# A change to a kernel

A Trainium2 kernel in Tile. Each change is traced through the code before it is run; then its result is given, and at the end why.

## The inputs

From the reference program:

~~~python
D_MODEL = 1024
BATCH = 1
SEQ = 512
DEPTH = 2
CHUNK = 64
EPS = 1e-6
NEG_INF = -1e30
N_BRANCH = 3
BR_WIDTH = 512
SGU_BLOCK = 128
SGU_GROUPS = 8
SGU_GROUP_DIM = BR_WIDTH // SGU_GROUPS
MLA_HEADS = 8
MLA_NOPE = 64
MLA_ROPE = 32
MLA_V = 64
MLA_QK = MLA_NOPE + MLA_ROPE
MLA_Q_RANK = 256
MLA_KV_RANK = 128
ROPE_BASE = 10000.0
Q_BLOCK = 128
CA_HEADS = 8
CA_HEAD_DIM = BR_WIDTH // CA_HEADS
LEFT_CHUNKS = 8
BAND = (LEFT_CHUNKS + 1) * CHUNK
REL_CLIP = 128
IN_WIDTHS = (BR_WIDTH, BR_WIDTH, BR_WIDTH,
             MLA_Q_RANK, MLA_KV_RANK, MLA_ROPE, BR_WIDTH,
             BR_WIDTH, BR_WIDTH, BR_WIDTH, BR_WIDTH,
             N_BRANCH * D_MODEL)
D_IN = sum(IN_WIDTHS)
kernel_name = "hybrid_sgu_mla_chunkattn_streaming"
_drawn_inputs = setup_inputs
def setup_inputs(seed: int = 0) -> dict:
    key = jax.random.key(seed)
    ks = jax.random.split(key, 16)
    f32 = jnp.float32
    L, D = DEPTH, D_MODEL
    nrm = lambda k, shape, s: jax.random.normal(k, shape, f32) * s
    return {
        "x": jax.random.normal(ks[0], (BATCH, SEQ, D), f32),
        "w_in": nrm(ks[1], (L, D, D_IN), D ** -0.5),
        "pre_g": 1.0 + nrm(ks[2], (L, D), 0.1),
        "post_g": 1.0 + nrm(ks[3], (L, D), 0.1),
        "sgu_ln_g": 1.0 + nrm(ks[4], (L, BR_WIDTH), 0.1),
        "sgu_ln_b": nrm(ks[5], (L, BR_WIDTH), 0.02),
        "sgu_w": nrm(ks[6], (L, SGU_GROUPS, SGU_BLOCK, SGU_BLOCK), SGU_BLOCK ** -0.5),
        "sgu_b": 1.0 + nrm(ks[7], (L, SGU_GROUPS, SGU_BLOCK), 0.1),
        "mla_q_norm_g": 1.0 + nrm(ks[8], (L, MLA_Q_RANK), 0.1),
        "mla_kv_norm_g": 1.0 + nrm(ks[9], (L, MLA_KV_RANK), 0.1),
        "mla_w_uq": nrm(ks[10], (L, MLA_Q_RANK, MLA_HEADS * MLA_QK), MLA_Q_RANK ** -0.5),
        "mla_w_ukv": nrm(ks[11], (L, MLA_KV_RANK, MLA_HEADS * (MLA_NOPE + MLA_V)), MLA_KV_RANK ** -0.5),
        "ca_rel_bias": nrm(ks[12], (L, CA_HEADS, 2 * REL_CLIP + 1), 0.5),
        "w_branch": nrm(ks[13], (L, N_BRANCH, BR_WIDTH, D), BR_WIDTH ** -0.5),
        "gate_b": nrm(ks[14], (L, N_BRANCH, D), 0.1),
        "w_out": nrm(ks[15], (L, D, D), D ** -0.5),
    }
def setup_inputs(seed=0):
    import zlib
    import numpy as np
    out = dict(_drawn_inputs(seed))
    spreads = {}
    factors = {'sgu_ln_b': 4.672, 'mla_q_norm_g': 4.733, 'mla_kv_norm_g': 2.946}
    for name, (base, spread) in spreads.items():
        noise = np.random.default_rng([zlib.crc32(name.encode()), seed]).standard_normal(out[name].shape)
        drawn = base * np.exp(spread * noise) if base else spread * noise
        out[name] = __import__('jax').numpy.asarray(drawn.astype(out[name].dtype))
    for name, factor in factors.items():
        out[name] = (out[name] * factor).astype(out[name].dtype)
    return out
~~~

## The kernel

This version passes the check below. Parts that the changes do not touch are left out, as marked.

~~~python
from contextlib import ExitStack
import concourse.bass as bass
import concourse.tile as tile
from concourse import bass_utils, mybir
from concourse.masks import make_identity
from concourse._compat import with_exitstack
F32 = mybir.dt.float32
F32R = mybir.dt.float32r
AF = mybir.ActivationFunctionType
ALU = mybir.AluOpType
AX = mybir.AxisListType
PSUM = bass.MemoryType.PSUM
P = 128
L = 2
D = 1024
S = 512
KT = D // P
TB = S // P
BW = 512
BT = BW // P
H = 8
QK = 96
NOPE = 64
ROPE = 32
HALF = ROPE // 2
# ... lines 26 to 58 stand in the diff
    x1 = dr.tile([S, D], F32, name="x1")
    ZB = 3 * PTS + 2 * P
# ... lines 61 to 72 stand in the diff
            e = g_ if cnt[0] % 2 == 0 else v_
        e.tensor_tensor(out=lo[:, :cols], in0=raw[:, :cols], in1=f32(hi[:, :cols]), op=ALU.subtract)
        return hi, lo
    def mm3(ps, lh, ll, rh, rl, start, stop):
        t_.matmul(out=ps, lhsT=lh, rhs=rh, start=start, stop=False)
        t_.matmul(out=ps, lhsT=lh, rhs=rl, start=False, stop=False)
        t_.matmul(out=ps, lhsT=ll, rhs=rh, start=False, stop=stop)
    def main():
# ... lines 81 to 129 stand in the diff
        ps = main()
        tbs = slice(tb * P, (tb + 1) * P)
        for j, (hi, lo) in enumerate(pieces):
            for kk in range(2):
                kt = 2 * j + kk
                mm3(ps[:, :n], A_h[:, kt, tbs], A_l[:, kt, tbs],
                    hi[:, kk * n:(kk + 1) * n], lo[:, kk * n:(kk + 1) * n], kt == 0, kt == KT - 1)
        return ps
    def fm_unit(src, done):
        hi, lo = split_w(src, 1024)
        ps = main()
        for kt in range(KT):
            mm3(ps, hi[:, kt * P:(kt + 1) * P], lo[:, kt * P:(kt + 1) * P],
                A_h[:, kt, :], A_l[:, kt, :], kt == 0, kt == KT - 1)
            if kt == KT // 2 - 1:
                yield 2.56
        done(ps)
        yield 2.56
# ... lines 148 to 162 stand in the diff
            ths = []
            def tanh(ps):
                th = tmp_t()
                s_.activation(out=th, in_=ps, func=AF.Tanh, scale=0.5,
                              bias=c["gbh"][:, i * KT + m:i * KT + m + 1])
                ths.append(th)
            yield from fm_unit(wgate[l, i * KT + m], tanh)
            th = ths[0]
            if m % 2 == 0:
                brw = split_w(wbr[l, i, m // 2], 1024)
            pb = main()
            o = (m % 2) * BW
            for kt in range(BT):
                mm3(pb, brw[0][:, o + kt * P:o + (kt + 1) * P], brw[1][:, o + kt * P:o + (kt + 1) * P],
                    ys[kt][0], ys[kt][1], kt == 0, kt == BT - 1)
            if i == 0:
                v_.scalar_tensor_tensor(out=mrg[:, m, :], in0=th, scalar=1.0, in1=pb, op0=ALU.add, op1=ALU.mult)
            else:
                v_.scalar_tensor_tensor(out=th, in0=th, scalar=1.0, in1=pb, op0=ALU.add, op1=ALU.mult)
# ... lines 182 to 190 stand in the diff
        for tb in range(TB):
            ps = tm_unit(pv, BW, tb)
            st = sm.tile([P, 6], F32, name="bst", tag="bst")
            v_.bn_stats(out=st, in_=ps)
            mv = sm.tile([P, 2], F32, name="bmv", tag="bmv")
            v_.bn_aggr(out=mv, in_=st)
            ve = sm.tile([P, 1], F32, name="bve", tag="bve")
            g_.tensor_scalar(out=ve, in0=mv[:, 1:2], scalar1=EPS, scalar2=None, op0=ALU.add)
            r = sm.tile([P, 1], F32, name="br", tag="br")
            g_.tensor_tensor(out=r, in0=ve, in1=mhalf[:, 0:1], op=ALU.pow)
            vn = tmp_t()
# ... lines 202 to 247 stand in the diff
    def ca_qk(l, kind, p, qk):
        hi, lo = qtile("qh"), qtile("ql")
        qk[(kind, p)] = (hi, lo)
        def done(ps):
            if kind == 0:
                s_.activation(out=hi, in_=ps, func=AF.Copy, scale=0.125)
                v_.scalar_tensor_tensor(out=lo, in0=ps, scalar=0.125, in1=f32(hi), op0=ALU.mult, op1=ALU.subtract)
            else:
                split_ps(hi, lo, ps)
# ... lines 257 to 263 stand in the diff
        nn = max(n, 256)
        ps = pss.tile([P, S], F32, name="ps_s", tag="ps_s")
        qs = slice(qb * P, (qb + 1) * P)
        mm3(ps[:, :nn], qh[:, qs], ql[:, qs], kh[:, :nn], kl[:, :nn], True, True)
        return ps, n
    def norm_p(pp, n, se):
        rc = sm.tile([P, 1], F32, name="rc", tag="rc")
        v_.reciprocal(out=rc, in_=se)
        v_.tensor_scalar(out=pp[:, :n], in0=pp[:, :n], scalar1=rc, scalar2=None, op0=ALU.mult)
    def turn_p(pp, qb):
        n = (qb + 1) * P
        pt = tpsum()
        for kb in range(qb + 1):
            t_.transpose(pt[:, kb * P:(kb + 1) * P], pp[:, kb * P:(kb + 1) * P], ident)
        src = pt[:, :n].rearrange("p (k q) -> p k q", k=qb + 1)
        def dst(T):
            b = T[:, qb * P:(qb + 1) * P]
            return bass.AP(b.tensor, b.offset, [list(b.ap[0]), [PTS, qb + 1], [1, P]])
        s_.copy(out=dst(PT_h), in_=src)
        v_.tensor_tensor(out=dst(PT_l), in0=src, in1=f32(dst(PT_h)), op=ALU.subtract)
    def av(h):
        po = pso.tile([P, S], F32, name="po", tag="po")
        for kb in range(TB):
            q0 = min(kb, 2) * P
            n = S - q0
            o = kb * PTS + q0
            lv = vt[:, kb, h * P:(h + 1) * P]
            t_.matmul(out=po[:, q0:], lhsT=lv, rhs=PT_h[:, o:o + n], start=kb == 0, stop=False)
            t_.matmul(out=po[:, q0:], lhsT=lv, rhs=PT_l[:, o:o + n], start=False, stop=kb == TB - 1)
        return po
    def add_halves(po, yo, j):
# ... lines 295 to 302 stand in the diff
        return y
    def split_v(tb, hs, ps_v, nh):
        dv = vt[:, tb, hs * P:(hs + nh) * P].rearrange("p (h s c) -> p h s c", s=2, c=64)
        s_.copy(out=dv[:, :, 0, :], in_=ps_v)
        v_.tensor_tensor(out=dv[:, :, 1, :], in0=ps_v, in1=f32(dv[:, :, 0, :]), op=ALU.subtract)
    def ca_v(l):
        pc = [split_w(wtm[l, 3, j], 1024, False) for j in range(4)]
        for tb in range(TB):
            ps = tm_unit(pc, BW, tb)
# ... lines 312 to 318 stand in the diff
    def ca_p(h, qb, q, k, bias):
        b0 = (h % 2) * 64
        bs = slice(b0, b0 + 64)
        ps, n = scores(q[0][bs], q[1][bs], k[0][bs], k[1][bs], qb)
        pp = p_t(qb)
        mx = sm.tile([P, 1], F32, name="mx", tag="mx")
        v_.tensor_tensor_reduce(out=pp[:, :n], in0=ps[:, :n], in1=bias[:, S - n:S], scale=1.0, scalar=-3e38,
                                op0=ALU.add, op1=ALU.max, accum_out=mx)
        nm = sm.tile([P, 1], F32, name="nm", tag="nm")
        g_.tensor_scalar(out=nm, in0=mx, scalar1=-1.0, scalar2=None, op0=ALU.mult)
        se = sm.tile([P, 1], F32, name="se", tag="se")
        s_.activation(out=pp[:, :n], in_=pp[:, :n], func=AF.Exp, bias=nm, accum_out=se)
        norm_p(pp, n, se)
        return pp
    def mla_p(qb, q, k):
        sc = QK ** -0.5
        ps, n = scores(q[0][0:QK], q[1][0:QK], k[0][0:QK], k[1][0:QK], qb)
        v_.memset(ps[0:64, n - 64:n], NEG)
        nm = sm.tile([P, 1], F32, name="nm", tag="nm")
        v_.tensor_reduce(out=nm, in_=ps[:, :n], axis=AX.X, op=ALU.max, negate=True)
        ns = sm.tile([P, 1], F32, name="mx", tag="mx")
        g_.tensor_scalar(out=ns, in0=nm, scalar1=sc, scalar2=None, op0=ALU.mult)
        pp = p_t(qb)
        se = sm.tile([P, 1], F32, name="se", tag="se")
        s_.activation(out=pp[:, :n], in_=ps[:, :n], func=AF.Exp, bias=ns, scale=sc, accum_out=se)
        norm_p(pp, n, se)
        return pp
    def rope(e, x1_, x2_, cs, sn, view):
        ts = [tmp_t(), tmp_t()]
        tv = [view(ts[i // 2][:, (i % 2) * 256:(i % 2) * 256 + 256]) for i in range(4)]
        e.tensor_tensor(out=tv[0], in0=x1_, in1=cs, op=ALU.mult)
        e.tensor_tensor(out=tv[1], in0=x2_, in1=sn, op=ALU.mult)
        e.tensor_tensor(out=tv[2], in0=x1_, in1=sn, op=ALU.mult)
# ... lines 352 to 358 stand in the diff
        for tb in range(TB):
            ps = tm_unit(pc, 416, tb)
            ss = sm.tile([P, 4], F32, name="ss", tag="ss")
            j = tmp_t()
# ... lines 363 to 370 stand in the diff
            yield 4.2
        rope(g_, krp[:, :, 0:HALF], krp[:, :, HALF:ROPE], cos, sin,
             lambda t: t[:, 0:64].rearrange("p (a b) -> p a b", b=HALF))
    def mla_c(c, st):
        ct = []
        for k in range(3):
# ... lines 377 to 383 stand in the diff
            ct.append(y)
            yield 0.3
        st["ct"] = ct
    def mla_up(l, hh, st):
        ct, krp = st["ct"], st["krp"]
        qh, ql = split_w(wuq[l, hh], 768, False)
        kh, kl = split_w(wukv[l, hh], 512, False)
        st["v", hh] = (kh, kl)
        st["k"] = []
        for tb in range(TB):
            tbs = slice(tb * P, (tb + 1) * P)
            ps = main()
            for kt in range(2):
                mm3(ps[:, 0:384], ct[kt][0][:, tbs], ct[kt][1][:, tbs],
                    qh[:, kt * 384:(kt + 1) * 384], ql[:, kt * 384:(kt + 1) * 384], kt == 0, kt == 1)
# ... lines 399 to 405 stand in the diff
            st["k"].append(kt_)
            yield 1.3
        qv = YT[:, :, 0:384].rearrange("p t (h c) -> p t h c", c=QK)
        sh = [P, TB, 4, HALF]
        rope(v_, qv[:, :, :, NOPE:NOPE + HALF], qv[:, :, :, NOPE + HALF:QK],
             cos.unsqueeze(2).broadcast_to(sh), sin.unsqueeze(2).broadcast_to(sh),
# ... lines 412 to 424 stand in the diff
        for tb in range(TB):
            t_.transpose(pt[0:QK, tb * P:(tb + 1) * P], src[tb][:, hl * QK:(hl + 1) * QK], ident)
        hi, lo = qtile("qh"), qtile("ql")
        split_ps(hi[0:QK], lo[0:QK], pt[0:QK])
        return hi, lo
    def run(gen):
        r = None
        for r in gen:
            pass
# ... lines 434 to 609 stand in the diff
    x = np.asarray(i['x'])
    w = np.asarray(i['w_in'])
    def tm(a, n):
        K = a.shape[1]
        return a.reshape(L, K // 256, 2, P, n).transpose(0, 1, 3, 2, 4).reshape(L, K // 256, P, 2 * n)
    def fm(a):
        K, M = a.shape[1:]
        return a.reshape(L, K // P, P, M // P, P).transpose(0, 3, 2, 1, 4).reshape(L, M // P, P, K)
    r = {'x': x.reshape(S, D)}
    r['wtm'] = np.stack([tm(w[:, :, a:a + 512], 512) for a in (512, 0, 1024, 3488)], 1)
    r['wqd'] = tm(w[:, :, 1536:1952], 416)
    r['wfm'] = fm(np.concatenate([w[:, :, a:a + 512] for a in (2464, 2976, 4000, 1952)], 2))
    r['wgate'] = fm(w[:, :, 4512:])
    uq = np.asarray(i['mla_w_uq'])
    r['wuq'] = np.stack([tm(uq[:, :, h * 384:(h + 1) * 384], 384)[:, 0] for h in range(2)], 1)
    ukv = np.asarray(i['mla_w_ukv'])
    r['wukv'] = ukv.reshape(L, P, 2, 4, 2, 64).transpose(0, 2, 1, 4, 3, 5).reshape(L, 2, P, 512)
    wb = np.asarray(i['w_branch'])
    r['wbr'] = wb.reshape(L, 3, BT, P, 4, 2, P).transpose(0, 1, 4, 3, 5, 2, 6).reshape(L, 3, 4, P, 1024)
    wo = np.asarray(i['w_out'])
# ... lines 630 to 649 stand in the diff
    import concourse.bacc as _bacc
    import concourse.tile as _tile
    from concourse import mybir as _mybir
    from concourse.bass_utils import run_bass_kernel_spmd as _run
    lay = _layout(inputs)
    nc = _bacc.Bacc("TRN2", target_bir_lowering=False, num_devices=1)
    arrays, args = {}, []
    for name in _INS:
        a = _np.ascontiguousarray(lay[name])
        arrays[f"in_{name}_dram"] = a
        args.append(nc.dram_tensor(f"in_{name}_dram", a.shape, _mybir.dt.from_np(a.dtype), kind="ExternalInput").ap())
    for i, (shape, dtype) in enumerate(_OUTS):
        dt = _mybir.dt.from_np(_np.dtype(dtype))
        args.append(nc.dram_tensor(f"out_{i}_dram", shape, dt, kind="ExternalOutput").ap())
# ... lines 664 to 667 left out
~~~

## The check

Each version is built for the chip and then run in the instruction-level simulator with its race detector on. The run must end, and the outputs must be finite and agree with the reference within bounds. A version can fail by a data race, a semaphore race, a deadlock, NaN or inf, wrong values, a read of memory that it has not written, or a refusal by the build. The simulator fills memory that was never written with NaN and refuses most reads of bytes that still belong to an earlier tile. Tile gives a tile its slot at its first write; tiles of one tag take their slots in the order in which the code first writes them, while other ready work may be reordered; a deadlock over slots is found when the kernel is built. The race detector takes semaphore waits and drains, with what follows from them, as order. Queue order serves between TensorE's matmuls and transposes, except in the row-tile case below; on another engine it does not order a compute instruction's write after an earlier compute instruction's read, whatever the distance. It also counts as data races, when nothing orders them, two engines on one PSUM bank and 32-partition quadrant, reads included; two matmuls from different row tiles of one tiling mode into one bank and quadrant; and two Pool instructions in which different Q7 cores both read or both write the same 16 partitions, the cores being counted from each operand's start partition. A wait on an engine's compute instruction covers its earlier compute instructions. Most reads of SBUF or PSUM bytes last written under another tensor's name are refused, padding included.

## Change 1, to the kernel above

~~~diff
--- before.py
+++ after.py
@@ -26,33 +26,35 @@
 EPS = 1e-6
 NEG = -1e30
 PTS = 384
+LAG = 3
+RATE = 4.0
 def f32(ap):
     return ap.bitcast(F32)
 @with_exitstack
 def trunk_kernel(ctx, tc, x, wtm, wqd, wuq, wukv, wfm, wgate, wbr, wout,
-                 pre_g, post_g, ln_g, ln_b, sgu_wt, sgu_bt, mla_g, rel, gate_b,
-                 cosd, sind, out):
+                 cols, post_g, ln_g, ln_b, sgu_wt, rel, csnd, out):
     nc = tc.nc
     v_, s_, g_, t_ = nc.vector, nc.scalar, nc.gpsimd, nc.tensor
     cst = ctx.enter_context(tc.tile_pool(name="cst", bufs=1))
     wp = ctx.enter_context(tc.tile_pool(name="wp", bufs=4))
     wk = ctx.enter_context(tc.tile_pool(name="wk", bufs=1))
     sm = ctx.enter_context(tc.tile_pool(name="sm", bufs=4))
-    psm = ctx.enter_context(tc.tile_pool(name="psm", bufs=4, space=PSUM))
+    psm = ctx.enter_context(tc.tile_pool(name="psm", bufs=3, space=PSUM))
     pss = ctx.enter_context(tc.tile_pool(name="pss", bufs=2, space=PSUM))
-    pst = ctx.enter_context(tc.tile_pool(name="pst", bufs=1, space=PSUM))
+    pst = ctx.enter_context(tc.tile_pool(name="pst", bufs=2, space=PSUM))
     pso = ctx.enter_context(tc.tile_pool(name="pso", bufs=1, space=PSUM))
     dr = ctx.enter_context(tc.tile_pool(name="dr", bufs=1, space=bass.MemoryType.DRAM))
     ident = cst.tile([P, P], F32, name="ident")
     make_identity(nc, ident)
     mhalf = cst.tile([P, 4], F32, name="mhalf")
     g_.memset(mhalf, -0.5)
-    cos = cst.tile([P, TB, HALF], F32, name="cos")
-    sin = cst.tile([P, TB, HALF], F32, name="sin")
+    csn = cst.tile([P, 2 * TB, HALF], F32, name="csn")
+    cos, sin = csn[:, 0:TB, :], csn[:, TB:2 * TB, :]
     A_h = cst.tile([P, KT, S], F32R, name="A_h")
     A_l = cst.tile([P, KT, S], F32R, name="A_l")
     mrg = cst.tile([P, KT, S], F32, name="mrg")
     YT = cst.tile([P, TB, BW], F32, name="YT")
+    X = cst.tile([P, 2 * BT, S], F32R, name="X")
     vt = cst.tile([P, TB, 2 * BW], F32R, name="vt")
     PT_h = cst.tile([P, TB * PTS + P], F32R, name="PT_h")
     PT_l = cst.tile([P, TB * PTS + P], F32R, name="PT_l")
@@ -61,12 +63,19 @@
     g_.memset(PT_h[:, ZB:ZB + P].bitcast(F32), 0.0)
     g_.memset(PT_l[:, ZB:ZB + P].bitcast(F32), 0.0)
     cnt = [0]
+    before = {}
+    def in_order(kind, ins):
+        if kind in before:
+            tc.add_manual_dep(ins.ins, before[kind].ins.name,
+                              mybir.DependencyInfo(mybir.DependencyClass.NoSync, mybir.DependencyReason.DATA),
+                              reason="order of weights")
+        before[kind] = ins
     def split_w(src_ap, cols, pool=True):
-        raw = wp.tile([P, 1024], F32, name="wraw", tag="wraw", bufs=3)
-        nc.sync.dma_start(out=raw[:, :cols], in_=src_ap)
-        hi = wp.tile([P, 1024], F32R, name="whi", tag="whi", bufs=4)
+        raw = wp.tile([P, 1024], F32, name="wraw_"+__import__('sys')._getframe(1).f_code.co_name, tag="wraw", bufs=3)
+        in_order("raw", nc.sync.dma_start(out=raw[:, :cols], in_=src_ap))
+        hi = wp.tile([P, 1024], F32R, name="whi_"+__import__('sys')._getframe(1).f_code.co_name, tag="whi", bufs=4)
         lo = wp.tile([P, 1024], F32R, name="wlo", tag="wlo", bufs=4)
-        s_.copy(out=hi[:, :cols], in_=raw[:, :cols])
+        in_order("hi", s_.copy(out=hi[:, :cols], in_=raw[:, :cols]))
         e = v_
         if pool:
             cnt[0] += 1
@@ -81,49 +90,53 @@
         return psm.tile([P, S], F32, name="pm", tag="pm")
     def tpsum():
         return pst.tile([P, S], F32, name="pt", tag="pt")
-    def rstd_of(ssum, n, k):
+    def rstd_of(ssum, n):
         ms = sm.tile([P, 4], F32, name="ms", tag="ms")
-        g_.tensor_scalar(out=ms[:, :k], in0=ssum, scalar1=1.0 / n, scalar2=EPS, op0=ALU.mult, op1=ALU.add)
+        g_.tensor_scalar(out=ms[:, 0:1], in0=ssum, scalar1=1.0 / n, scalar2=EPS, op0=ALU.mult, op1=ALU.add)
         r = sm.tile([P, 4], F32, name="rs", tag="rs")
-        g_.tensor_tensor(out=r[:, :k], in0=ms[:, :k], in1=mhalf[:, :k], op=ALU.pow)
+        g_.tensor_tensor(out=r[:, 0:1], in0=ms[:, 0:1], in1=mhalf[:, 0:1], op=ALU.pow)
         return r
+    def rstd_rows(ss):
+        ms = sm.tile([P, 4], F32, name="ms", tag="ms")
+        v_.scalar_tensor_tensor(out=ms[:, 0:1], in0=ss[:, 0:1], scalar=EPS, in1=ss[:, 1:2], op0=ALU.add, op1=ALU.add)
+        r = sm.tile([P, 4], F32, name="rs", tag="rs")
+        g_.tensor_tensor(out=r[:, 0:1], in0=ms[:, 0:1], in1=mhalf[:, 0:1], op=ALU.pow)
+        return r
+    def x_rows(tb):
+        return f32(X[:, 2 * tb:2 * tb + 2, :])
     def qtile(nm):
         return wk.tile([P, S], F32R, name=nm, tag="qk", bufs=8)
-    def bias_t():
-        return wk.tile([P, S], F32, name="bias", tag="bias", bufs=2)
-    def kn_t():
-        return wk.tile([P, 4 * QK], F32, name="kn", tag="kn", bufs=4)
+    def bk_t(n):
+        return wk.tile([P, n], F32, name="bk", tag="bk", bufs=4)
     def tmp_t():
-        return wk.tile([P, S], F32, name="tmp", tag="tmp", bufs=3)
+        return wk.tile([P, S], F32, name="tmp", tag="tmp", bufs=4)
     def p_t(qb):
         return wk.tile([P, (qb + 1) * P], F32, name=f"pp{qb}", tag=f"pp{qb}", bufs=1)
-    def norm_x(l, tb, xa, xb, consts):
+    def norm_x(tb, c):
+        xr = x_rows(tb)
         ss = sm.tile([P, 4], F32, name="ss", tag="ss")
         j = tmp_t()
-        s_.activation(out=j, in_=xa, func=AF.Square, accum_out=ss[:, 0:1])
-        s_.activation(out=j, in_=xb, func=AF.Square, accum_out=ss[:, 1:2])
-        sq = sm.tile([P, 4], F32, name="sq", tag="sq")
-        g_.tensor_tensor(out=sq[:, 0:1], in0=ss[:, 0:1], in1=ss[:, 1:2], op=ALU.add)
-        r = rstd_of(sq[:, 0:1], D, 1)
-        for hf, xx in enumerate((xa, xb)):
+        for hf in range(2):
+            s_.activation(out=j, in_=xr[:, hf, :], func=AF.Square, scale=D ** -0.5, accum_out=ss[:, hf:hf + 1])
+        r = rstd_rows(ss)
+        for hf in range(2):
             xs = tmp_t()
-            v_.tensor_scalar(out=xs, in0=xx, scalar1=r[:, 0:1], scalar2=None, op0=ALU.mult)
+            v_.tensor_scalar(out=xs, in0=xr[:, hf, :], scalar1=r[:, 0:1], scalar2=None, op0=ALU.mult)
             pt = tpsum()
             for k in range(4):
                 t_.transpose(pt[:, k * P:(k + 1) * P], xs[:, k * P:(k + 1) * P], ident)
             for k in range(4):
                 d = hf * 4 + k
                 sl = (slice(None), d, slice(tb * P, (tb + 1) * P))
-                pg = consts["pre"][:, d:d + 1]
+                pg = c["pre"][:, d:d + 1]
                 s_.activation(out=A_h[sl], in_=pt[:, k * P:(k + 1) * P], func=AF.Copy, scale=pg)
                 v_.scalar_tensor_tensor(out=A_l[sl], in0=pt[:, k * P:(k + 1) * P], scalar=pg,
                                         in1=f32(A_h[sl]), op0=ALU.mult, op1=ALU.subtract)
     def load_consts(l):
-        c = {}
-        for nm, src, n in (("pre", pre_g, KT), ("gb", gate_b, 3 * KT), ("sb", sgu_bt, H), ("mg", mla_g, 3)):
-            c[nm] = cst.tile([P, n], F32, name=f"c_{nm}_{l}")
-            nc.sync.dma_start(out=c[nm], in_=src[l])
-        c["gbh"] = cst.tile([P, 3 * KT], F32, name=f"c_gbh_{l}")
+        t = cst.tile([P, 4 * KT + H + 3], F32, name=f"col_{l}")
+        nc.sync.dma_start(out=t, in_=cols[l])
+        c = {"pre": t[:, 0:KT], "gb": t[:, KT:4 * KT], "sb": t[:, 4 * KT:4 * KT + H], "mg": t[:, 4 * KT + H:]}
+        c["gbh"] = cst.tile([P, 3 * KT], F32, name=f"gbh_{l}")
         g_.tensor_scalar(out=c["gbh"], in0=c["gb"], scalar1=0.5, scalar2=None, op0=ALU.mult)
         return c
     def tm_unit(pieces, n, tb):
@@ -148,15 +161,17 @@
     def split_ps(hi, lo, ps):
         s_.copy(out=hi, in_=ps)
         v_.tensor_tensor(out=lo, in0=ps, in1=f32(hi), op=ALU.subtract)
-    def silu2(ps):
+    def silu2(ps, long):
         th = tmp_t()
         s_.activation(out=th, in_=ps, func=AF.Tanh, scale=0.5)
-        zs = wk.tile([P, S], F32, name="zs", tag="zs", bufs=2)
+        zs = wk.tile([P, S], F32, name="zs", tag="zs", bufs=2) if long else th
         v_.scalar_tensor_tensor(out=zs, in0=th, scalar=1.0, in1=ps, op0=ALU.add, op1=ALU.mult)
         return zs
-    def y_pair(tag):
-        return (wk.tile([P, S], F32R, name=tag + "h", tag=tag + "h", bufs=4),
-                wk.tile([P, S], F32R, name=tag + "l", tag=tag + "l", bufs=4))
+    def yb_pair():
+        return (wk.tile([P, S], F32R, name="ybh", tag="ybh", bufs=4),
+                wk.tile([P, S], F32R, name="ybl", tag="ybl", bufs=4))
+    def x_pair(k):
+        return X[:, k, :], X[:, BT + k, :]
     def gate_units(l, c, i, ys, last):
         brw = None
         for m in range(KT):
@@ -182,9 +197,9 @@
                 e = v_ if last else g_
                 e.tensor_tensor(out=mrg[:, m, :], in0=mrg[:, m, :], in1=th, op=ALU.add)
             yield 2.56
-    def sgu_v(l, c):
-        lng = bias_t()
-        lnb = bias_t()
+    def sgu_v(l):
+        lng = wk.tile([P, S], F32, name="lng", tag="zs", bufs=2)
+        lnb = wk.tile([P, S], F32, name="lnb", tag="zs", bufs=2)
         nc.sync.dma_start(out=lng, in_=ln_g[l:l + 1, :].broadcast_to([P, BW]))
         nc.sync.dma_start(out=lnb, in_=ln_b[l:l + 1, :].broadcast_to([P, BW]))
         pv = [split_w(wtm[l, 0, j], 1024, False) for j in range(4)]
@@ -202,46 +217,46 @@
             v_.tensor_scalar(out=vn, in0=ps, scalar1=mv[:, 0:1], scalar2=r, op0=ALU.subtract, op1=ALU.mult)
             g_.tensor_tensor(out=vn, in0=vn, in1=lng, op=ALU.mult)
             g_.tensor_tensor(out=vn, in0=vn, in1=lnb, op=ALU.add)
-            s_.copy(out=vt[:, tb, 0:BW], in_=vn)
-            v_.tensor_tensor(out=vt[:, tb, BW:], in0=vn, in1=f32(vt[:, tb, 0:BW]), op=ALU.subtract)
-            yield 5.1
-    def sgu_u(l):
-        pu = [split_w(wtm[l, 1, j], 1024, False) for j in range(4)]
-        for tb in range(TB):
-            ps = tm_unit(pu, BW, tb)
-            s_.copy(out=YT[:, tb, :], in_=ps)
+            hi, lo = x_pair(tb)
+            s_.copy(out=hi, in_=vn)
+            v_.tensor_tensor(out=lo, in0=vn, in1=f32(hi), op=ALU.subtract)
             yield 5.1
     def sgu_mix(l, c):
-        raw = wp.tile([P, 1024], F32, name="wraw", tag="wraw", bufs=3)
+        raw = wp.tile([P, 1024], F32, name="wraw_"+__import__('sys')._getframe(1).f_code.co_name, tag="wraw", bufs=3)
         nc.sync.dma_start(out=raw, in_=sgu_wt[l])
         g_.affine_select(out=raw.rearrange("p (g t) -> p g t", g=H), in_=raw.rearrange("p (g t) -> p g t", g=H),
                          pattern=[[0, H], [1, P]], compare_op=ALU.is_ge, fill=0.0, base=0, channel_multiplier=-1)
-        wh = wp.tile([P, 1024], F32R, name="whi", tag="whi", bufs=4)
-        wl = wp.tile([P, 1024], F32R, name="wlo", tag="wlo", bufs=4)
+        wh, wl = PT_h[:, 0:1024], PT_l[:, 0:1024]
         s_.copy(out=wh, in_=raw)
         v_.tensor_tensor(out=wl, in0=raw, in1=f32(wh), op=ALU.subtract)
         for g in range(H):
             gs = slice(g * P, (g + 1) * P)
-            ps = main()
+            cs = slice(g * 64, (g + 1) * 64)
+            ps = pss.tile([P, S], F32, name="ps_s", tag="ps_s")
             po = ps[:, 0:TB * 64].rearrange("p (b c) -> p b c", b=TB)
-            mm3(po, wh[:, gs], wl[:, gs], vt[:, :, g * 64:(g + 1) * 64], vt[:, :, BW + g * 64:BW + (g + 1) * 64],
-                True, True)
-            uu = YT[:, :, g * 64:(g + 1) * 64]
-            v_.scalar_tensor_tensor(out=uu, in0=po, scalar=c["sb"][:, g:g + 1], in1=uu, op0=ALU.add, op1=ALU.mult)
-        yield 2.6
+            mm3(po, wh[:, gs], wl[:, gs], X[:, 0:BT, cs], X[:, BT:2 * BT, cs], True, True)
+            s_.activation(out=mrg[:, 0:TB, cs], in_=po, func=AF.Identity, bias=c["sb"][:, g:g + 1])
+            if g % 4 == 3:
+                yield 1.3
+    def sgu_u(l):
+        pu = [split_w(wtm[l, 1, j], 1024, False) for j in range(4)]
+        for tb in range(TB):
+            ps = tm_unit(pu, BW, tb)
+            v_.tensor_tensor(out=mrg[:, tb, :], in0=ps, in1=mrg[:, tb, :], op=ALU.mult)
+            yield 5.1
     def sgu_z(l):
         pz = [split_w(wtm[l, 2, j], 1024, False) for j in range(4)]
         for tb in range(TB):
             ps = tm_unit(pz, BW, tb)
-            zs = silu2(ps)
-            g_.tensor_tensor(out=YT[:, tb, :], in0=YT[:, tb, :], in1=zs, op=ALU.mult)
+            zs = silu2(ps, False)
+            g_.tensor_tensor(out=mrg[:, tb, :], in0=mrg[:, tb, :], in1=zs, op=ALU.mult)
             yield 5.1
     def sgu_y(ys):
         for k in range(BT):
             pt = tpsum()
             for tb in range(TB):
-                t_.transpose(pt[:, tb * P:(tb + 1) * P], YT[:, tb, k * P:(k + 1) * P], ident)
-            y = y_pair("ya")
+                t_.transpose(pt[:, tb * P:(tb + 1) * P], mrg[:, tb, k * P:(k + 1) * P], ident)
+            y = x_pair(k)
             split_ps(y[0], y[1], pt)
             ys.append(y)
             yield 0.3
@@ -257,7 +272,7 @@
         yield from fm_unit(wfm[l, kind * 4 + p], done)
     def z_unit(l, kind, p, zd):
         def done(ps):
-            zd[p] = silu2(ps)
+            zd[p] = silu2(ps, True)
         yield from fm_unit(wfm[l, kind * 4 + p], done)
     def scores(qh, ql, kh, kl, qb):
         n = (qb + 1) * P
@@ -295,8 +310,7 @@
         tt = tmp_t()
         s_.copy(out=tt[0:64], in_=po[64:128])
         v_.tensor_tensor(out=yo[64 * j:64 * j + 64], in0=po[0:64], in1=tt[0:64], op=ALU.add)
-    def finish_y(yo, zs, tag):
-        y = y_pair(tag)
+    def finish_y(yo, zs, y):
         g_.tensor_tensor(out=yo, in0=yo, in1=zs, op=ALU.mult)
         s_.copy(out=y[0], in_=yo)
         v_.tensor_tensor(out=y[1], in0=yo, in1=f32(y[0]), op=ALU.subtract)
@@ -312,7 +326,7 @@
             split_v(tb, 0, ps.rearrange("p (h c) -> p h c", c=64), H)
             yield 5.1
     def ca_bias(l, h):
-        bias = bias_t()
+        bias = bk_t(S)
         nc.sync.dma_start(out=bias, in_=rel[l, h])
         g_.memset(bias[0:64, S - 64:S], NEG)
         return bias
@@ -352,7 +366,7 @@
         e.tensor_tensor(out=tv[3], in0=x2_, in1=cs, op=ALU.mult)
         e.tensor_tensor(out=x1_, in0=tv[0], in1=tv[1], op=ALU.subtract)
         e.tensor_tensor(out=x2_, in0=tv[2], in1=tv[3], op=ALU.add)
-    def mla_down(l, c, st):
+    def mla_down(l, st):
         pc = [split_w(wqd[l, j], 832, False) for j in range(4)]
         krp = wk.tile([P, TB, ROPE], F32, name="krp", tag="krp")
         st["krp"] = krp
@@ -363,8 +377,8 @@
             s_.activation(out=j[:, 0:256], in_=ps[:, 0:256], func=AF.Square, accum_out=ss[:, 0:1])
             s_.activation(out=j[:, 256:384], in_=ps[:, 256:384], func=AF.Square, accum_out=ss[:, 1:2])
             s_.copy(out=krp[:, tb, :], in_=ps[:, 384:416])
-            rq = rstd_of(ss[:, 0:1], 256, 1)
-            rk = rstd_of(ss[:, 1:2], 128, 1)
+            rq = rstd_of(ss[:, 0:1], 256)
+            rk = rstd_of(ss[:, 1:2], 128)
             v_.tensor_scalar(out=YT[:, tb, 0:256], in0=ps[:, 0:256], scalar1=rq[:, 0:1], scalar2=None, op0=ALU.mult)
             v_.tensor_scalar(out=YT[:, tb, 256:384], in0=ps[:, 256:384], scalar1=rk[:, 0:1], scalar2=None,
                              op0=ALU.mult)
@@ -377,7 +391,7 @@
             pt = tpsum()
             for tb in range(TB):
                 t_.transpose(pt[:, tb * P:(tb + 1) * P], YT[:, tb, k * P:(k + 1) * P], ident)
-            y = y_pair("ya")
+            y = yb_pair()
             mg = c["mg"][:, k:k + 1]
             s_.activation(out=y[0], in_=pt, func=AF.Copy, scale=mg)
             v_.scalar_tensor_tensor(out=y[1], in0=pt, scalar=mg, in1=f32(y[0]), op0=ALU.mult, op1=ALU.subtract)
@@ -399,7 +413,7 @@
             s_.copy(out=YT[:, tb, 0:384], in_=ps[:, 0:384])
             ps = main()
             mm3(ps[:, 0:256], ct[2][0][:, tbs], ct[2][1][:, tbs], kh[:, 0:256], kl[:, 0:256], True, True)
-            kt_ = kn_t()
+            kt_ = bk_t(4 * QK)
             kv = kt_.rearrange("p (h c) -> p h c", c=QK)
             s_.copy(out=kv[:, :, 0:NOPE], in_=ps[:, 0:256].rearrange("p (h c) -> p h c", c=NOPE))
             g_.tensor_copy(out=kv[:, :, NOPE:QK], in_=krp[:, tb:tb + 1, :].broadcast_to([P, 4, ROPE]))
@@ -412,13 +426,15 @@
              lambda t: t.rearrange("p (a h b) -> p a h b", h=4, b=HALF))
     def mla_v(l, hh, st):
         ct = st["ct"]
-        kh, kl = st["v", hh]
+        kh, kl = st.pop(("v", hh))
         for tb in range(TB):
             tbs = slice(tb * P, (tb + 1) * P)
             ps = main()
             mm3(ps[:, 0:256], ct[2][0][:, tbs], ct[2][1][:, tbs], kh[:, 256:512], kl[:, 256:512], True, True)
             split_v(tb, hh * 4, ps[:, 0:256].rearrange("p (h c) -> p h c", c=64), 4)
             yield 0.4
+        if hh == 1:
+            del st["ct"]
     def mla_qk(st, hl, which):
         src = st["k"] if which else [YT[:, tb, :] for tb in range(TB)]
         pt = tpsum()
@@ -434,176 +450,155 @@
         return r
     def step(gen):
         return next(gen, None)
-    xs = []
     for tb in range(TB):
-        xa, xb = qtile("xa"), qtile("xb")
-        nc.sync.dma_start(out=f32(xa), in_=x[tb * P:(tb + 1) * P, 0:512])
-        nc.sync.dma_start(out=f32(xb), in_=x[tb * P:(tb + 1) * P, 512:1024])
-        xs.append((f32(xa), f32(xb)))
+        nc.sync.dma_start(out=x_rows(tb), in_=x[tb * P:(tb + 1) * P, :].rearrange("p (a b) -> p a b", a=2))
         if tb == 0:
             cl = [load_consts(0)]
     for tb in range(TB):
-        norm_x(0, tb, *xs[tb], cl[0])
-    nc.sync.dma_start(out=cos, in_=cosd)
-    nc.sync.dma_start(out=sin, in_=sind)
-    cl.append(load_consts(1))
+        norm_x(tb, cl[0])
+    dgen = None
     for l in range(L):
         c = cl[l]
-        if l == 0:
-            vgen = sgu_v(l, c)
-        run(vgen)
         qk, zc, zb, st = {}, {}, {}, {}
         ya, yc, yb = [], [], []
-        run(ca_qk(l, 0, 0, qk))
-        run(ca_qk(l, 1, 0, qk))
-        run(sgu_u(l))
-        run(ca_qk(l, 0, 1, qk))
+        if l == 0:
+            dgen = mla_down(l, st)
+            step(dgen)
+            nc.sync.dma_start(out=csn, in_=csnd)
+            cl.append(load_consts(1))
+        else:
+            st = st1
+        run(dgen)
+        vgen = sgu_v(l)
+        step(vgen)
+        run(mla_c(c, st))
+        run(vgen)
+        run(mla_up(l, 0, st))
+        run(mla_v(l, 0, st))
+        run(z_unit(l, 3, 0, zb))
         run(sgu_mix(l, c))
-        run(ca_qk(l, 1, 1, qk))
-        run(ca_v(l))
+        bq = {(0, w): mla_qk(st, 0, w) for w in range(2)}
         ga = gate_units(l, c, 0, ya, False)
-        gc = gate_units(l, c, 2, yc, False)
-        def part(g, n):
-            for _ in range(3 * n):
-                yield next(g)
-        def fill_c():
+        gb = gate_units(l, c, 1, yb, False)
+        def fill_gen():
+            yield from sgu_u(l)
             yield from sgu_z(l)
-            yield from z_unit(l, 2, 0, zc)
             yield from sgu_y(ya)
-            yield from part(ga, 2)
-            yield from ca_qk(l, 0, 2, qk)
-            yield from ca_qk(l, 1, 2, qk)
-            yield from part(ga, 1)
-            yield from z_unit(l, 2, 1, zc)
-            yield from part(ga, 1)
-            yield from ca_qk(l, 0, 3, qk)
-            yield from ca_qk(l, 1, 3, qk)
-            yield from part(ga, 2)
-            yield from z_unit(l, 2, 2, zc)
-            yield from part(ga, 2)
-            yield from mla_down(l, c, st)
-            yield from z_unit(l, 2, 3, zc)
-            yield from mla_c(c, st)
-            yield from mla_up(l, 0, st)
-        def fill_b():
-            yield from z_unit(l, 3, 0, zb)
-            yield from mla_v(l, 0, st)
-            yield from z_unit(l, 3, 1, zb)
-            yield from part(gc, 3)
-            yield from z_unit(l, 3, 2, zb)
-            yield from part(gc, 1)
-            yield from mla_v(l, 1, st)
-            yield from part(gc, 1)
-            yield from z_unit(l, 3, 3, zb)
-            yield from gc
-        fc, fb = fill_c(), fill_b()
-        credit = [0.0]
-        def fill(g, us):
-            credit[0] += us
-            while credit[0] > 0:
-                t = next(g, None)
+            yield from ga
+            yield from gb
+        fg = fill_gen()
+        ev = [(1, 5, lambda: z_unit(l, 3, 1, zb)),
+              (9, 11, lambda: mla_up(l, 1, st)),
+              (12, 13, lambda: mla_v(l, 1, st)),
+              (14, 17, lambda: z_unit(l, 3, 2, zb)),
+              (22, 25, lambda: z_unit(l, 3, 3, zb)),
+              (28, 29, lambda: ca_qk(l, 0, 0, qk)),
+              (29, 30, lambda: ca_qk(l, 1, 0, qk)),
+              (32, 33, lambda: ca_qk(l, 0, 1, qk)),
+              (33, 34, lambda: ca_qk(l, 1, 1, qk)),
+              (35, 38, lambda: ca_v(l)),
+              (39, 40, lambda: z_unit(l, 2, 0, zc)),
+              (41, 42, lambda: ca_qk(l, 0, 2, qk)),
+              (42, 43, lambda: ca_qk(l, 1, 2, qk)),
+              (45, 46, lambda: z_unit(l, 2, 1, zc)),
+              (49, 50, lambda: ca_qk(l, 0, 3, qk)),
+              (50, 51, lambda: ca_qk(l, 1, 3, qk)),
+              (53, 54, lambda: z_unit(l, 2, 2, zc)),
+              (60, 61, lambda: z_unit(l, 2, 3, zc))]
+        live = []
+        credit = 0.0
+        pps, bias, yo = {}, {}, None
+        NS = 16 * TB
+        for i in range(NS + LAG + 1):
+            h, qb = divmod(i, TB)
+            if h < H:
+                pps[i] = mla_p(qb, bq[h, 0], bq[h, 1])
+                if qb == TB - 1:
+                    del bq[h, 0], bq[h, 1]
+            elif h < 2 * H:
+                p = (h - H) // 2
+                pps[i] = ca_p(h - H, qb, qk[(0, p)], qk[(1, p)], bias[h - H])
+                if qb == TB - 1:
+                    del bias[h - H]
+                    if h % 2 == 1:
+                        del qk[(0, p)], qk[(1, p)]
+            if H <= h + 1 < 2 * H and qb == 1:
+                bias[h + 1 - H] = ca_bias(l, h + 1 - H)
+            if h + 1 < H:
+                o = 2 if h + 1 == 4 else 0
+                if o <= qb < o + 2:
+                    bq[h + 1, qb - o] = mla_qk(st, (h + 1) % 4, qb - o)
+                    if (h + 1) % 4 == 3 and qb - o == 1:
+                        del st["k"]
+            ha, qa = divmod(i - LAG - 1, TB)
+            if i > LAG and qa == TB - 1:
+                p = (ha % H) // 2
+                if ha % 2 == 0:
+                    yo = wk.tile([P, S], F32, name="yo", tag="yo", bufs=1)
+                add_halves(av(ha % H), yo, ha % 2)
+                if ha % 2 == 1:
+                    if ha < H:
+                        yb.append(finish_y(yo, zb.pop(p), yb_pair()))
+                    else:
+                        yc.append(finish_y(yo, zc.pop(p), x_pair(p)))
+            if LAG <= i < NS + LAG:
+                turn_p(pps.pop(i - LAG), (i - LAG) % TB)
+            credit += RATE
+            live += [[b, g()] for a, b, g in ev if a == i]
+            for e in list(live):
+                while i == e[0] or credit > 0:
+                    t = next(e[1], None)
+                    if t is None:
+                        live.remove(e)
+                        break
+                    credit -= t
+            while credit > 0:
+                t = next(fg, None)
                 if t is None:
                     break
-                credit[0] -= t
-        pps, bias, bq, yos = {}, {0: ca_bias(l, 0)}, {}, {}
-        up1 = None
-        for i in range(16 * TB + 3):
-            h, qb = divmod(i, TB)
-            if h < 2 * H:
-                if h < H:
-                    p = h // 2
-                    pps[i] = ca_p(h, qb, qk[(0, p)], qk[(1, p)], bias[h])
-                    if qb == 1 and h < H - 1:
-                        bias[h + 1] = ca_bias(l, h + 1)
-                else:
-                    pps[i] = mla_p(qb, bq[h - H, 0], bq[h - H, 1])
-            nb = h + 1 - H
-            if 0 <= nb < H:
-                if nb == 0:
-                    if qb == 2:
-                        run(fc)
-                    if qb == 3:
-                        bq[0, 0] = mla_qk(st, 0, 0)
-                        bq[0, 1] = mla_qk(st, 0, 1)
-                else:
-                    o = 2 if nb == 4 else 0
-                    if nb == 4 and qb == 0:
-                        up1 = mla_up(l, 1, st)
-                        step(up1)
-                        step(up1)
-                    if nb == 4 and qb == 1:
-                        run(up1)
-                    if qb == o:
-                        bq[nb, 0] = mla_qk(st, nb % 4, 0)
-                    if qb == o + 1:
-                        bq[nb, 1] = mla_qk(st, nb % 4, 1)
-            ha, qa = divmod(i - 3, TB)
-            if i >= 3 and qa == TB - 1:
-                p = (ha % H) // 2
-                if ha % 2 == 0:
-                    yos[0] = wk.tile([P, S], F32, name="yo", tag="yo", bufs=1)
-                add_halves(av(ha % H), yos[0], ha % 2)
-                if ha % 2 == 1:
-                    if ha < H:
-                        yc.append(finish_y(yos[0], zc[p], "yc"))
-                    else:
-                        yb.append(finish_y(yos[0], zb[p], "ya"))
-            if 2 <= i < 16 * TB + 2:
-                turn_p(pps.pop(i - 2), (i - 2) % TB)
-            fill(fc if h < H else fb, 4.6 if h < H else 2.7)
-        run(fb)
-        run(gate_units(l, c, 1, yb, True))
+                credit -= t
+        run(fg)
+        run(gate_units(l, c, 2, yc, True))
         for m in range(KT):
             s_.activation(out=A_h[:, m, :], in_=mrg[:, m, :], func=AF.Copy, scale=0.25)
             v_.scalar_tensor_tensor(out=A_l[:, m, :], in0=mrg[:, m, :], scalar=0.25, in1=f32(A_h[:, m, :]),
                                     op0=ALU.mult, op1=ALU.subtract)
         pg = []
         for hf in range(2):
-            t = bias_t()
+            t = bk_t(S)
             nc.sync.dma_start(out=t, in_=post_g[l:l + 1, hf * 512:(hf + 1) * 512].broadcast_to([P, 512]))
             pg.append(t)
-        xsrc = x if l == 0 else x1
-        o0 = []
+        xsrc, xdst = (x, x1) if l == 0 else (x1, out)
         sss = []
-        po = [split_w(wout[l, 0, j], 1024, False) for j in range(4)]
-        for tb in range(TB):
-            ps = tm_unit(po, BW, tb)
-            ss = sm.tile([P, 4], F32, name="ss", tag="ss")
-            j = tmp_t()
-            s_.activation(out=j, in_=ps, func=AF.Square, accum_out=ss[:, 0:1])
-            o = YT[:, tb, :]
-            s_.copy(out=o, in_=ps)
-            o0.append(o)
-            sss.append(ss)
-        po = [split_w(wout[l, 1, j], 1024, False) for j in range(4)]
-        for tb in range(TB):
-            rows = slice(tb * P, (tb + 1) * P)
-            ps = tm_unit(po, BW, tb)
-            ss = sss[tb]
-            j = tmp_t()
-            s_.activation(out=j, in_=ps, func=AF.Square, accum_out=ss[:, 1:2])
-            sq = sm.tile([P, 4], F32, name="sq", tag="sq")
-            g_.tensor_tensor(out=sq[:, 0:1], in0=ss[:, 0:1], in1=ss[:, 1:2], op=ALU.add)
-            r = rstd_of(sq[:, 0:1], D, 1)
-            xn = []
-            if l < L - 1 and tb > 0:
-                norm_x(l + 1, tb - 1, *xns, cl[l + 1])
-            for hf, src in enumerate((o0[tb], ps)):
-                xt = f32(qtile("xt"))
-                nc.sync.dma_start(out=xt, in_=xsrc[rows, hf * 512:(hf + 1) * 512])
-                t = tmp_t()
-                v_.scalar_tensor_tensor(out=t, in0=src, scalar=r[:, 0:1], in1=pg[hf], op0=ALU.mult, op1=ALU.mult)
-                v_.tensor_tensor(out=xt, in0=xt, in1=t, op=ALU.add)
-                dst = x1 if l < L - 1 else out
-                nc.sync.dma_start(out=dst[rows, hf * 512:(hf + 1) * 512], in_=xt)
-                xn.append(xt)
-            xns = xn
+        for tb in range(TB):
+            nc.sync.dma_start(out=x_rows(tb), in_=xsrc[tb * P:(tb + 1) * P, :].rearrange("p (a b) -> p a b", a=2))
+        for hf in range(2):
+            po = [split_w(wout[l, hf, j], 1024, False) for j in range(4)]
+            for tb in range(TB):
+                ps = tm_unit(po, BW, tb)
+                if hf == 1 and l < L - 1 and tb > 0:
+                    norm_x(tb - 1, cl[l + 1])
+                if hf == 0:
+                    sss.append(sm.tile([P, 4], F32, name="sso", tag="sso"))
+                ss = sss[tb]
+                s_.activation(out=tmp_t(), in_=ps, func=AF.Square, scale=D ** -0.5, accum_out=ss[:, hf:hf + 1])
+                o = YT[:, tb, :] if hf == 0 else tmp_t()
+                v_.tensor_tensor(out=o, in0=ps, in1=pg[hf], op=ALU.mult)
+                if hf == 0:
+                    continue
+                r = rstd_rows(ss)
+                xr = x_rows(tb)
+                for k, src in enumerate((YT[:, tb, :], o)):
+                    v_.scalar_tensor_tensor(out=xr[:, k, :], in0=src, scalar=r[:, 0:1], in1=xr[:, k, :],
+                                            op0=ALU.mult, op1=ALU.add)
+                nc.sync.dma_start(out=xdst[tb * P:(tb + 1) * P, :].rearrange("p (a b) -> p a b", a=2), in_=xr)
         if l < L - 1:
-            vgen = sgu_v(l + 1, cl[l + 1])
-            step(vgen)
-            norm_x(l + 1, TB - 1, *xns, cl[l + 1])
-_INS = ['x', 'wtm', 'wqd', 'wuq', 'wukv', 'wfm', 'wgate', 'wbr', 'wout', 'pre_g', 'post_g', 'ln_g', 'ln_b',
-        'sgu_wt', 'sgu_bt', 'mla_g', 'rel', 'gate_b', 'cosd', 'sind']
+            st1 = {}
+            dgen = mla_down(l + 1, st1)
+            step(dgen)
+            norm_x(TB - 1, cl[l + 1])
+_INS = ['x', 'wtm', 'wqd', 'wuq', 'wukv', 'wfm', 'wgate', 'wbr', 'wout', 'cols', 'post_g', 'ln_g', 'ln_b',
+        'sgu_wt', 'rel', 'csnd']
 _OUTS = [((512, 1024), 'float32')]
 def _layout(i):
     import numpy as np
@@ -630,20 +625,19 @@
     r['wout'] = np.stack([tm(wo[:, :, h * 512:(h + 1) * 512], 512) for h in range(2)], 1)
     def col(a):
         return a.reshape(L, -1, P).transpose(0, 2, 1)
-    r['pre_g'] = col(np.asarray(i['pre_g']))
+    r['cols'] = np.concatenate([col(np.asarray(i['pre_g'])), col(np.asarray(i['gate_b']).reshape(L, 3 * D)),
+                                np.asarray(i['sgu_b']).transpose(0, 2, 1), col(np.asarray(i['mla_q_norm_g'])),
+                                col(np.asarray(i['mla_kv_norm_g']))], 2)
     r['post_g'] = np.asarray(i['post_g'])
     r['ln_g'] = np.asarray(i['sgu_ln_g'])
     r['ln_b'] = np.asarray(i['sgu_ln_b'])
     r['sgu_wt'] = np.asarray(i['sgu_w']).transpose(0, 3, 1, 2).reshape(L, P, H * P)
-    r['sgu_bt'] = np.asarray(i['sgu_b']).transpose(0, 2, 1)
-    r['mla_g'] = col(np.concatenate([np.asarray(i['mla_q_norm_g']), np.asarray(i['mla_kv_norm_g'])], 1))
     d = 384 + np.arange(P)[:, None] - np.arange(S)[None, :]
     r['rel'] = np.asarray(i['ca_rel_bias'])[:, :, np.clip(d, -128, 128) + 128]
-    r['gate_b'] = col(np.asarray(i['gate_b']).reshape(L, 3 * D))
     inv = (np.float32(10000.0) ** (-np.arange(HALF, dtype=np.float32) / np.float32(HALF))).astype(np.float32)
     ang = np.arange(S, dtype=np.float32)[:, None] * inv[None, :]
-    for nm, f in (('cosd', np.cos), ('sind', np.sin)):
-        r[nm] = f(ang).astype(np.float32).reshape(TB, P, HALF).transpose(1, 0, 2)
+    r['csnd'] = np.concatenate([f(ang).astype(np.float32).reshape(TB, P, HALF).transpose(1, 0, 2)
+                                for f in (np.cos, np.sin)], 1)
     return r
 def kernel(**inputs):
     import numpy as _np
~~~

### Trace

1. Hunks in order.
 - Constants: `LAG`, `RATE`; inputs packed into `cols`, `csnd`.
 - Pools: `psm` 4 to 3 banks, `pst` 1 to 2; new `X` [128, 8, 512].
 - `split_w`: manual NoSync edges between raw DMAs and between hi copies; the wraw and whi tile names carry the caller's name; tags and `bufs` (wraw 3, whi 4, wlo 4) unchanged.
 - `rstd_rows`, `x_rows`, `bk_t` (4 slots), `tmp` 3 to 4 slots, `norm_x` from `X`, one `col_l` tile.
 - `silu2`/`zs`, `yb_pair`, `x_pair`.
 - SGU: `sgu_v` writes `X`; `sgu_mix` uses `PT_h`/`PT_l` as weights and `mrg` as scratch; `sgu_u`, `sgu_z`, `sgu_y` work in `mrg`.
 - `finish_y`, `ca_bias`, `mla_*`: tile sources.
 - Main loop: MLA heads first, then the chunk heads; an event table `ev` interleaved with `fg`; output stage through `X`.

2. PSUM: 3 + 2 + 2 + 1 = 8 banks, all that exist per partition.

3. SBUF per partition in bytes, with 32-byte padding. The cst pool: ident 512, mhalf 32, csn 512, A_h and A_l 32768, mrg 16384, YT 8192, X 16384, vt 16384, PT_h and PT_l 13312, two col tiles 384, two gbh 192: 105056. The wp pool: 11 x 4096 = 45056. The wk pool: qk 16384, bk 8192, tmp 8192, pp 5120, zs 4096, yb 16384, yo 2048, krp 512: 60928. The sm pool: 12 tags x 4 x 32 = 1536. Total 212576. The Trainium skill's SBUF page gives about 208 KiB usable, so only a few hundred bytes remain on this count.

4. Does `sgu_mix` destroy the zero block of `PT_h`? ZB = 3·384 + 256 = 1408, so the block is 1408..1535; `PT_h[:, 0:1024]` stops short. `av` reads 0..511, 512..895, 1024..1279 and 1408..1663; all but the zero block are rewritten by `turn_p` of qb 0 to 3 before `av`. Values hold.

5. Loop lag. `pps[i]` reuses the slot of i-4, turned at iteration i-1. `av` of head h runs at i = 4h+7; its last turn is at 4h+6, and the next head's first turn follows `av` in the same iteration. The last i is 67, giving i-4 = 63, head 15. Consistent.

6. `vt`: MLA head 7's `av` is at i = 35, before that iteration's events; `ca_v` starts at 35 with deadline 38, and chunk head 0's `av` is at 39. `zs`: `zb[2]` starts at 14, after `zb[0]` is popped at 11; `zc[2]` starts at 53, after `zc[0]` is popped at 43. `qk`: two heads of four tiles fill 8 slots; chunk pair 1 starts at 32, after MLA head 7's last scores at 31. `bk`: the second `mla_up` starts at 9, after `bq[3, 1]` in that same iteration. `yb`: three `ct` tiles plus `yb[0]` at 11 make four; `yb[1]` at 19 follows `mla_v(l, 1)`, due at 13. These slot lifetimes agree with the event table.

7. The remaining slot question is whi/wlo: can a generator holding four pieces be suspended while another one calls `split_w`? `sgu_u` opens with `pu = [split_w(wtm[l, 1, j], 1024, False) for j in range(4)]`, filling all four whi and all four wlo slots, and yields after every tb. Each piece is read by `tm_unit(pu, BW, tb)` up to tb = 3, so no slot is freed earlier.

8. Credits by hand, layer 0. i = 0: credit 4.0, no event with a = 0, so `fg` runs `sgu_u`: four splits, tb = 0, `yield 5.1`, credit -1.1. i = 1: credit 2.9; `(1, 5, lambda: z_unit(l, 3, 1, zb))` goes live. As 2.9 > 0, its `fm_unit` runs `split_w(src, 1024)`, asking for a fifth whi, then `main()` and half the matmuls: credit 0.34. Still positive, so the second half and `done` follow: credit -2.22. i = 2: credit 1.78, the event ends, and only now `fg` traces `sgu_u` tb = 1. tb = 2 and 3 are traced later still.

9. Can the fifth whi get a slot? Every holder is a `pu` piece, awaiting the matmuls of tb = 3. Those write a `pm` tile made by `main()` inside `tm_unit`. `fm_unit` also takes its PSUM tile from `main()`, under the same tag `pm`. The first writes to tag `pm` keep code order: tb 0, z_unit, tb 1, tb 2, tb 3.

10. Could reordering save it, by running tb 1 to 3 ahead of the z_unit? Ready work may move, but tb 1's `pm` first write may not precede z_unit's. z_unit's first write is `t_.matmul(out=ps, lhsT=lh, rhs=rh, ...)` with `lh` the fifth whi, written by `s_.copy(out=hi...)`, which needs the slot. The cycle is: fifth whi waits for the release of `pu[0]`; that waits for tb 3's matmuls; they wait behind tb 1's `pm` write; that waits for z_unit's `pm` write; that waits for the fifth whi. Three `pm` banks do not help, since the order and not the bank count binds.

11. Does the old loop contain this pattern? There `fill_c` is one serial generator, so `z_unit` follows all of `sgu_z`; `ca_v`, the other four-piece holder, ran outright. When `up1` cut into `fb`, a suspended gate unit held at most its own hi and `brw`. The event table is what first puts a split between the steps of a four-piece holder. `step(vgen)` is also suspended with four pieces, but only `mla_c` comes between, and it calls no `split_w`; `step(dgen)` is followed by loads or `norm_x` only.

12. `X` after that: `sgu_y` puts ya in `X`, and `finish_y(..., x_pair(p))` overwrites it from i = 43. Nothing forces `ga` to be finished by then; only credit does. Through i = 43, 44 x 4 = 176 units are granted. Before `ga`, `sgu_u` and `sgu_z` cost 40.8 and `sgu_y` 1.2; `ga` itself costs 8 x 7.68 = 61.4, total about 103. Events up to 43: four z_units at 5.1, six `ca_qk` at 5.1, `ca_v` 20.4, `mla_up` and `mla_v` 5.2 + 1.6 plus any yield in unprinted lines, about 78. The sum is near 181 against 176, so this is tight, but it comes after the build and cannot be settled here.

13. Weighing: the slot cycle of steps 7 to 10 is reached at i = 1 of layer 0 and does not depend on timing, so it comes before any run-time value question such as step 12. The expected result is that the build finds a deadlock over whi/pm slots.

Verdict before the run: it deadlocks (chance of passing: 7 in 100).

### Result

The version deadlocked.

~~~text
DeadlockException: Deadlock detected!
Tile wraw_sgu_z_1209 (needed by I-1210, InstDMACopy from kernel.py::75) is waiting for a slot of tag 'wraw' of pool 'wp' (bufs=3); all of that tag's slots are held by wraw_fm_unit_969, wraw_sgu_z_1197, wraw_sgu_z_1203.
Tile whi_fm_unit_971 (needed by I-973, InstTensorCopy from kernel.py::78) is waiting for a slot of tag 'whi' of pool 'wp' (bufs=4); all of that tag's slots are held by whi_sgu_u_897, whi_sgu_u_903, whi_sgu_u_909, whi_sgu_u_915.
Tile po_1493 (needed by I-1494, InstMatmult from kernel.py::306) is waiting for a slot of tag 'po' (without tag= or offset=, a tile's tag is its name) of pool 'pso' (bufs=1); all of that tag's slots are held by po_1266.
Tile pt_1619 (needed by I-1620, InstMatmult from kernel.py::292) is waiting for a slot of tag 'pt' (without tag= or offset=, a tile's tag is its name) of pool 'pst' (bufs=2); all of that tag's slots are held by pt_1510, pt_1581.
Tile pp2_1687 (needed by I-1689, InstActivation from kernel.py::357) is waiting for a slot of tag 'pp2' (without tag= or offset=, a tile's tag is its name) of pool 'wk' (bufs=1); all of that tag's slots are held by pp2_1408.
If the tiles on a line above must be live at the same time, raise bufs= for their tag or give some of them another tag.
  line 658, in kernel: with _tile.TileContext(nc) as tc:
~~~

## Trying a fix

Steps 7 to 10 found it: `whi_fm_unit_971` waits behind `whi_sgu_u_897`, 903, 909 and 915. The same slip awaits `sgu_z` beside events or the `kh` kept from `mla_up` to `mla_v`, and `ca_v` beside a gate's `brw`. `fg` must yield with no weights held.

~~~diff
--- before.py
+++ after.py
@@ -182,5 +182,5 @@
                               bias=c["gbh"][:, i * KT + m:i * KT + m + 1])
                 ths.append(th)
-            yield from fm_unit(wgate[l, i * KT + m], tanh)
+            run(fm_unit(wgate[l, i * KT + m], tanh))
             th = ths[0]
             if m % 2 == 0:
@@ -197,5 +197,6 @@
                 e = v_ if last else g_
                 e.tensor_tensor(out=mrg[:, m, :], in0=mrg[:, m, :], in1=th, op=ALU.add)
-            yield 2.56
+            if m % 2 == 1:
+                yield 15.36
     def sgu_v(l):
         lng = wk.tile([P, S], F32, name="lng", tag="zs", bufs=2)
@@ -244,5 +245,5 @@
             ps = tm_unit(pu, BW, tb)
             v_.tensor_tensor(out=mrg[:, tb, :], in0=ps, in1=mrg[:, tb, :], op=ALU.mult)
-            yield 5.1
+        yield 20.4
     def sgu_z(l):
         pz = [split_w(wtm[l, 2, j], 1024, False) for j in range(4)]
@@ -251,5 +252,5 @@
             zs = silu2(ps, False)
             g_.tensor_tensor(out=mrg[:, tb, :], in0=mrg[:, tb, :], in1=zs, op=ALU.mult)
-            yield 5.1
+        yield 20.4
     def sgu_y(ys):
         for k in range(BT):
@@ -490,5 +491,5 @@
         ev = [(1, 5, lambda: z_unit(l, 3, 1, zb)),
               (9, 11, lambda: mla_up(l, 1, st)),
-              (12, 13, lambda: mla_v(l, 1, st)),
+              (9, 13, lambda: mla_v(l, 1, st)),
               (14, 17, lambda: z_unit(l, 3, 2, zb)),
               (22, 25, lambda: z_unit(l, 3, 3, zb)),
~~~

Every `fg` yield now falls where no weight piece is live, and `fg` cannot run between `mla_up` and `mla_v`. The larger charges shift the schedule: by hand, `ga` is traced by i = 27, before X is overwritten at 43, and `gb` starts at 46, after `yb` is complete at 35. Buffer counts stay the same. What remains is the narrow SBUF margin, or a race or value fault that the deadlock hid. Chance of passing: 77 in 100.

The patched version was refused by the build.

~~~text
DOES NOT COMPILE: [INTERNAL_ERROR] [NCC_INLA001] Unhandled exception with message: === BIR verification failed ===
Reason: Instruction output is consumed by FP32r matmult I-814 but is not rounded to FP32r
Instruction: I-100
Opcode: DMACopy
Instruction Source: (DMACopy: I-100)Source Kernel "kernel:"File "kernel.py",line 455
Output index: 0
Argument AP:
Access Pattern: [[4096,128],[1,1024]]
Offset: 0
Memory Location: {X_93}@SB<0,74912>(128x16384)#Internal DebugInfo: <X_93||[128, 8, 512]>
[cut]
~~~

### A second try, on top of the first

The deadlock is gone; a fault that it hid now shows. The message, cut after its first stack frames, says that DMACopy I-100, at line 455, writes X_93 unrounded while FP32r matmul I-814 consumes that location. Its pattern of 1024 elements at offset 0 fits `x_rows(0)`. Change 1 put the raw input and the residual sums, written through `f32(X[...])`, into the one tile whose `x_pair` pieces are matmul operands. The earlier kernel also loaded x unrounded into F32R slots of tag `qk`, but as tiles of their own. The uses follow one another in time, so the repair gives each use its own X tile in the same slot, without more SBUF. That also covers the unrounded `scalar_tensor_tensor` writes into `xr`.

~~~diff
--- before.py
+++ after.py
@@ -471,4 +471,5 @@
             st = st1
         run(dgen)
+        X = cst.tile([P, 2 * BT, S], F32R, name="X")
         vgen = sgu_v(l)
         step(vgen)
@@ -570,4 +571,5 @@
             nc.sync.dma_start(out=t, in_=post_g[l:l + 1, hf * 512:(hf + 1) * 512].broadcast_to([P, 512]))
             pg.append(t)
+        X = cst.tile([P, 2 * BT, S], F32R, name="X")
         xsrc, xdst = (x, x1) if l == 0 else (x1, out)
         sss = []
~~~

The nested functions read the current X, so rows and matmul pieces become separate locations in one slot of 16384 bytes. Each tile's last use is traced before the next one's first write: `norm_x` and the stores before `sgu_v`, the final gates before the reload. No slot cycle follows by hand, and every matmul piece has an F32R writer. A race or value fault in the reworked stages could still appear. Chance of passing: 77 in 100.

The patched version passed the check.

The pass, not on a chip, confirms that the two patches together get past both faults: the first removes the slot cycle, and the second only ends the verifier's refusal. `sgu_v` had already overwritten all of X with rounded pieces before `sgu_mix` reads it, so by the printed order no FP32r matmul read raw x before that patch either; the same bytes are now separate memory locations to the verifier. Also, the gate and `mla_v` edits were not tried alone. Coarser yields give up interleaving inside `sgu_u`, `sgu_z` and gate pairs, and each new X tile waits for the whole previous one. "every matmul piece has an F32R writer" is true of the pieces in X but not of every operand: the zero blocks of `PT_h` and `PT_l` are memset through `.bitcast(F32)`.

## Why change 1 failed

The deciding rule is in the check's text: tiles of one tag are first written in code order, so a spare `pm` bank cannot let later blocks overtake. Before the change the outright `run(sgu_u(l))` and `run(ca_v(l))` and the serial `fill_c` kept a split from coming between the steps of these four-piece holders. The second rule is the verifier's: it refuses an unrounded DMA copy from a kernel input into the memory location of an FP32r matmul operand, even where a rounded write replaces the bytes before the matmul reads them; the zero memsets into `PT_h` and `PT_l` it let pass. Separate `xa` and `xb` tiles had kept raw x out of it.

On a chip. The build stops while the instructions are being ordered, so no program exists and nothing reaches a chip.

The trace in hindsight. Steps 7 to 10 decided the first fault; the message shows the `sgu_u` holders, while the `pm` link of step 10 stays inferred. No step foresaw the refusal over X. Step 11 is wrong to call `ca_v` "the other four-piece holder" of the old kernel: `sgu_u`, run outright, and `mla_down`, inside `fill_c`, held four pieces too. Its conclusion stands.

Step 12 is false in "44 x 4 = 176" as the figure to compare and in "cannot be settled here". At i = 43 `finish_y` stands before `credit += RATE`, so 43 x 4 = 172 units had been granted. For `ga` to trace its last matmuls in i = 42, 100.88 + 78.4 = 179.28 must already be spent; in i = 41, 174.16 against 168. With those yields `yc[0]` would overwrite X in trace order while `ga` still has to read it: wrong values, had the build got that far.

The patched version lacks this: its larger steps borrow credit, and by hand the last pair of `ga` is traced at i = 27.

To carry over. When a serial fill of generators becomes an interleaved one, list the tiles each generator holds across a yield and check that whatever may cut in fits the remaining slots, or that the holder's last uses do not stand behind it through another shared tag, here `pm`, whose first writes keep code order. When one tile takes over several uses, check that all its writers suit its strictest reader, or give each use a tile of its own.
